# A change to a kernel

A Trainium2 kernel in raw Bass. Each change is traced through the code before it is run; then its result is given, and at the end why.

## The inputs

From the reference program:

~~~python
D_MODEL = 1024
BATCH = 1
SEQ = 256
DEPTH = 1
GRID_W = 64
CTX_LEN = 256
HEAD_DIM = 64
A_HEADS = 4
R_HEADS = 4
R_DK = 64
R_DV = 128
A_QK = A_HEADS * 2 * HEAD_DIM
A_V = A_HEADS * 2 * HEAD_DIM
R_QK = R_HEADS * R_DK
R_V = R_HEADS * R_DV
D_IN = 2 * A_QK + A_V + 2 * R_QK + 2 * R_V
D_MIX = A_V + R_V
Q_BLOCK = 128
RET_CHUNK = 128
ROPE_BASE = 10000.0
N_EXPERTS = 64
N_GROUPS = 8
TOPK_GROUPS = 4
TOP_K = 8
D_EXPERT = D_MODEL // 4
D_SHARED = D_MODEL // 4
ROUTED_SCALE = 2.5
MOE_BLOCK = 128
NORM_EPS = 1e-6
DEPTH_2 = 2
CHUNK = 64
N_EVEN = (DEPTH_2 + 1) // 2
N_ODD = DEPTH_2 // 2
DEEPNORM_ALPHA = (2.0 * DEPTH_2) ** 0.25
DEEPNORM_BETA = (8.0 * DEPTH_2) ** -0.25
D_FF = 2816
N_SUB = 3
LN_EPS = 1e-5
RMS_EPS = 1e-6
NEG_INF = -1e30
A_HEADS_2 = 8
A_HEAD_DIM = 64
A_WIDTH = A_HEADS_2 * A_HEAD_DIM
IDX_HEADS = 8
IDX_DIM = 64
TOPK_MAX = 256
SPARSE_Q_BLOCK = 32
B_HEADS = 4
B_HEAD_DIM = 128
B_WIDTH = B_HEADS * B_HEAD_DIM
CONV_K = 4
EVEN_IN = sum(EVEN_SIZES)
C_HEADS = 16
def setup_inputs(seed=0):
    out = dict(first_inputs(seed))
    for name, value in second_inputs(seed + 1).items():
        if name != "x":
            out[name + "_2"] = value
    return out
def setup_inputs(seed=0):
    import zlib
    import numpy as np
    out = dict(_drawn_inputs(seed))
    spreads = {}
    factors = {'lambda_k1': 8.0,
     'lambda_q2': 8.0,
     'mod_b_2': 3.779,
     'gdn_a_log_2': 8.0,
     'gdn_dt_bias_2': 2.959,
     'gdn_norm_g_2': 8.0,
     'mla_q_norm_g_2': 8.0,
     'mla_kv_norm_g_2': 8.0}
    for name, (base, spread) in spreads.items():
        noise = np.random.default_rng([zlib.crc32(name.encode()), seed]).standard_normal(out[name].shape)
        drawn = base * np.exp(spread * noise) if base else spread * noise
        out[name] = __import__('jax').numpy.asarray(drawn.astype(out[name].dtype))
    for name, factor in factors.items():
        out[name] = (out[name] * factor).astype(out[name].dtype)
    return out
~~~

## The kernel

This version passes the check below. Parts that the changes do not touch are left out, as marked.

~~~python
import math
from contextlib import ExitStack
import numpy as np
import concourse.bass as bass
from concourse import mybir
P = 128
D = 1024
KT = D // P
T = 256
TT = T // P
HALF = 256
N_EXP = 64
# ... lines 13 to 15 left out
SLOT = KT * HALF
# ... lines 17 to 35 left out
ADA_LATE = 16
CAP = 32
# ... lines 38 to 44 left out
FIRST_MODS = 12
DECAY_AT = (2, 4, 6)
SILU_AT = {10: (0,), 11: (1,), 12: (2, 3), 13: (4, 5)}
def step_order():
# ... lines 49 to 52 left out
    for k in kinds:
        if k == "s":
            steps.append(("second", rank["d"] - 2))
        elif k == "o":
# ... lines 57 to 72 left out
def step_blocks(step):
# ... lines 74 to 76 left out
    base = 2 * CAP if kind == "second" else 0
    return [(r + g // 2, base + CAP * (g % 2)) for g in range(4)]
# ... lines 79 to 108 left out
    for kt in range(2):
# ... lines 110 to 112 left out
    for kt in range(2):
# ... lines 114 to 138 left out
    before = np.concatenate([(kt * P + p)[:, None] < tok[None, :] for kt in range(2)], axis=1).astype(np.float32)
# ... lines 140 to 162 left out
def build(nc, A, out, h2_rows, moe_rows):
# ... lines 164 to 169 left out
    with ctx:
        sems = {}
        def S(name):
            if name not in sems:
                sems[name] = ctx.enter_context(nc.semaphore(name))
            return sems[name]
        def sb(name, shape, dt=F32):
            return ctx.enter_context(nc.sbuf_tensor(name, shape, dt))
        BIG = sb("ring", [P, 17, SLOT])
        MR = BIG[:, 0:2]
        WR = BIG[:, 2:8]
        ARENA = BIG[:, 8:17].rearrange("p a n -> p (a n)")
        XS = sb("x_streams", [P, 2, KT, T])
        H = sb("h", [P, 2, KT, T])
        SQ = sb("squares", [P, KT, T])
        HID = sb("hidden", [P, 2, 2, T])
        SIL = sb("silu_gate", [P, 2, 2, T])
# ... lines 187 to 203 left out
        PS = ctx.enter_context(nc.psum_tensor("ps", [P, 8, 512], F32))
# ... lines 205 to 210 left out
        U_IN = H[:, 0]
# ... lines 212 to 227 left out
        uses = {}
        def take(name, bank, full=None, free=None):
# ... lines 230 to 247 left out
        def plan(name, bank, full=None, free=None):
            return settle(take(name, bank, full, free))
        loads = []
        released = []
        def load(view, width, rel):
            loads.append((view, width))
            released.append(rel)
# ... lines 255 to 268 left out
        for n in range(12):
            if n < 6:
                rel = uses[f"pj{2 * n + 1}"].full
            elif n < 8:
# ... lines 273 to 289 left out
            plan(f"ha{n}", 4 + n)
        plan("hn_r", 0)
        for n in range(2):
            plan(f"hr{n}", 1 + n)
        out_loads = {}
        def plan_out(tag, w):
            out_loads[tag] = len(loads)
            for n in range(4):
                last_free = {"wout": ("x_ready", 1), "hout": ("residual", 2), "mout": ("residual", 5)}[tag]
                u = plan(f"{tag}{n}", 4 + n, free=last_free if n == 3 else None)
                load(w[n], SLOT, u.full)
        plan_out("wout", A["w_out"])
        plan("ms_second", 0)
        plan("second_row", 7)
# ... lines 304 to 317 stand in the diff
        plan("moe_tab", 7, full=("table_full", N_TABLES), free=("posted", N_TABLES))
        for i in range(N_STEPS):
            plan(f"mx{i}a", 0)
            plan(f"mx{i}b", 1)
            plan(f"mg{i}", 2 + i % 2)
            plan(f"mh{i}", 4)
            plan(f"my{i}a", 5)
            plan(f"my{i}b", 6)
        for n in range(4):
            plan(f"moe_r{n}", 4 + n, free=("x_ready", 2) if n == 3 else None)
        OVER_AT = [i for i in range(N_STEPS) if STEPS[i][0] == "over"]
        LOADED = [i for i in range(N_STEPS) if STEPS[i][0] in ("pair", "quad")]
        RUNS = {i: [j for j in (i, i + 1) if j == i or STEPS[j:j + 1] == [("second", STEPS[i][1])]] for i in LOADED}
        NEED = []
# ... lines 332 to 341 left out
        def cell(at, part, x):
            n = CELL[at, part, x]
            b = EARLY[n] if n in EARLY else (9, 11, 13, 15, 7)[ring(n)]
            return BIG[:, b:b + 2, :]
# ... lines 346 to 361 left out
        def plan_units(tag, n, gate, up, down):
# ... lines 363 to 366 left out
            for e in range(n):
                used = ("hidden_ready", unit0 + e + 1)
# ... lines 369 to 405 left out
        for a in range(ADA_LATE):
            plan_mod(("ada", a))
        for m in range(FIRST_MODS):
# ... lines 409 to 504 left out
        def wait(eng, pair):
            eng.wait_ge(S(pair[0]), pair[1])
        def slot_view(L, width, kt=KT):
# ... lines 508 to 524 left out
        ATTM = HID[:, :, :, :].rearrange("p a b t -> p (a b) t")
        RETM = U_IN[:, 4:8, :]
        MSQ = ar(13568, KT, T)
        SEL4 = ar(17664, 4, P)
        DIST = SQ[:, :, :].rearrange("p (a k) t -> p a k t", a=2)
        ADROW = [buf[0:2, a].rearrange("p b t -> p (b t)") for buf in (SIL, HID) for a in range(2)]
        free_up = cell(N_STEPS - 2, "up", 1), cell(N_STEPS - 1, "up", 0)
        ROWS = [x.rearrange("p (k n) -> p k n", k=2) for x in (
            BIG[:, 1, :], free_up[0][:, 0, :], free_up[0][:, 1, :], BIG[:, 4, :],
            BIG[:, 5, :], BIG[:, 6, :], free_up[1][:, 0, :], free_up[1][:, 1, :])]
        TOKENS = BC[:, 256:512]
        KEPT_AT = [GW[:, 0, :], GW[:, 1, :], BC[:, 0:256]]
        H2T = SQ[:, :, :].rearrange("p (t a) n -> p t (a n)", t=2)
        halves = lambda x: [x[:, 4 * b:4 * b + 4, :].rearrange("p a n -> p (a n)") for b in range(2)]
        XG = halves(AXS) + halves(U_IN)
        XGT = [MIX[:, 4 * b:4 * b + 4, :].rearrange("p a (c n) -> p a c n", c=2) for b in range(2)]
        YB = [MR[:, 0, 0:D], MR[:, 0, D:2 * D]] + halves(SQ)
# ... lines 542 to 548 stand in the diff
        DW_F = MEAN[:, 0:32].rearrange("p (l t g c) -> p l t g c", t=2, g=4, c=2)
        DW_S = K0[:, 256:256 + 4 * SORTED].rearrange("p (l t g c) -> p l t g c", t=2, g=4, c=2)
        OH = [GW[:, :, :].rearrange("p a t -> p (a t)").rearrange("p (q s) -> p q s", s=CAP),
              BC[:, :].rearrange("p (q s) -> p q s", s=CAP)]
        BEFORE = GW
        C_SLOT, C_ROW0, C_OFF, C_TIE = MC[:, 0:32], MC[:, 32:34], MC[:, 34:42], MC[0:N_EXP, 42:106]
        C_STEP, C_OWN, C_EROW, C_BLOCK = (MC[0:N_EXP, a:z] for a, z in ((106, 110), (110, 111), (111, 239), (239, 267)))
        ORD = MIX[:, 0:4, :].rearrange("p a n -> p (a n)")
        O_WANT, O_LOW, O_CAP, O_RANK, O_UNDER = (ORD[0:N_EXP, a:z] for a, z in (
            (0, SORTED), (SORTED, 2 * SORTED), (3 * SORTED, 3 * SORTED + 64), (3 * SORTED + 64, 3 * SORTED + 128),
            (3 * SORTED + 128, 3 * SORTED + 192)))
        O_OFF = ORD[:, 2 * SORTED:3 * SORTED]
        SEL, SEL_T = (ORD[0:N_EXP, a:a + SORTED] for a in (3 * SORTED + 192, 4 * SORTED + 192))
        OV_T = MIX[0:N_EXP, 4:8, :]
        EM = HID[0:N_EXP, 1].rearrange("p a t -> p (a t)")
        E_KEY, E_JUNK, E_PERM, E_SELB, E_TMPB = (EM[:, a:z] for a, z in ((0, 64), (64, 128), (128, 192), (192, 220), (224, 252)))
        E_N, E_K, E_RANK, E_CAP, E_EX, E_NOV, E_BEG, E_END, E_OFF = (EM[:, 256 + a:257 + a] for a in range(9))
        TAB = PS[:, 7, 0:2 * N_STEPS].rearrange("p (l c) -> p l c", c=2)
# ... lines 567 to 622 left out
        ROUTE_S, ROUTE_SEL, ROUTE_X, ROUTE_W, ROUTE_D, ROUTE_G = route(0), route(1), route(2), route(3), route(4), route(5)
# ... lines 624 to 636 left out
        CHKF = sb("chunk_row", [P, T])
        EXI = CHKF[0:1, 0:N_EXP].bitcast(I32)
# ... lines 639 to 646 left out
        s_sum = small(156, 4)
        s_r = small(160, 4)
        s_max2, s_sum2, s_r2 = small(164, 4), small(168, 4), small(172, 4)
        s_gc = small(176, 8)
        s_kd = small(184, 8)
        s_g = small(192, 8)
        s_beta = small(200, 8)
        s_nega = small(208, 4)
        s_slope = small(8, 4)
        s_posc = small(212, 2)
        s_chc = small(214, 2)
        g1c = small(216, 8)
        sc2 = small(224, 8)
        u_sc, u_sh = small(232, 8), small(240, 8)
# ... lines 661 to 667 stand in the diff
        def _(sp):
            for s in range(2):
                sp.dma_start(XS[:, s].rearrange("p k t -> p (k t)"), A["streams"][s]).then_inc(S("streams_in"), 16)
            sp.dma_start(K0[:, :], A["k_always"][:, :]).then_inc(S("always_in"), 16)
            def fetch(L):
                view, n = loads[L]
                if L >= SLOTS:
                    wait(sp, released[L - SLOTS])
                sp.dma_start(WR[:, L % SLOTS, 0:n], view).then_inc(S(f"weights_in{L % SLOTS}"), 16)
            def fetch_all(L0, n):
                for L in range(L0, L0 + n):
# ... lines 679 to 687 stand in the diff
                if n >= FIRST:
                    wait(sp, cell_read(n - FIRST if n < FIRST + CELLS else n - CELLS))
                for f in free:
                    wait(sp, f)
                if n >= FIRST:
                    wait(sp, cell_in(n - IN_FLIGHT))
                if part == "up":
                    half, pair = divmod(x, len(up_cells(at)) // 2)
                    cols = slice(half * SLOT, (half + 1) * SLOT)
                else:
                    pair, cols = x, slice(0, SLOT)
# ... lines 699 to 705 stand in the diff
                    else:
# ... lines 707 to 726 stand in the diff
                wait(sp, rows_out(b, len(range(b, KEPT[0], 4))))
            up_read = uses[f"mg{OVER_AT[-1]}"].full
            down_read = uses[f"my{OVER_AT[-1]}b"].full
            before_last, last = (cell_read(CELL[N_STEPS - 2, "up", 1]), cell_read(CELL[N_STEPS - 1, "up", 0]))
            read = up_read, before_last, before_last, up_read, down_read, down_read, last, last
            back = moe_rows.rearrange("(t p k) n -> t p k n", t=2, p=P)
            for c in range(8):
                wait(sp, read[c])
                k = c - c % 2
                sp.dma_start(ROWS[c], back[c % 2, :, k:k + 2, :]).then_inc(S(back_in(c)[0]), 16)
            first_units = ph["ffn0"].L0
            fetch_all(first_units, 2)
            sp.wait_ge(S("routed"), ADDED)
            fetch_all(first_units + 2, SLOTS - 2)
# ... lines 741 to 750 left out
            for n in range(4):
                sp.wait_ge(S("result_ready"), 2 * n + 2)
                sp.dma_start(out[:, 2 * n:2 * n + 2, :], X[:, 2 * n:2 * n + 2, :]).then_inc(S("out_stored"), 16)
            sp.wait_ge(S("out_stored"), 16 * 4)
        @block.tensor
        def _(pe):
# ... lines 757 to 759 left out
            def open_bank(name):
                u = uses[name]
                if u.prev is not None:
                    wait(pe, u.prev.free)
                return PS[:, u.bank]
            def full(ins, name):
                ins.then_inc(S(uses[name].full[0]), 1)
# ... lines 767 to 849 left out
            def diff_scores(u):
# ... lines 851 to 853 left out
                for m in range(2):
                    b = PS[:, uses[f"ds{u}a"].bank + m]
# ... lines 856 to 870 left out
            def ret_scores(h):
# ... lines 872 to 874 left out
                for m in range(2):
                    b = PS[:, uses[f"rs{h}a"].bank + m]
# ... lines 877 to 929 left out
            def project_out(tag, k, norm=None, halves=((0, KT),), between=None, first=None):
                for a, z in halves:
                    wait(pe, ("mix_ready", k) if z == KT else first)
                    for n in range(4):
# ... lines 934 to 938 left out
                        b = PS[:, uses[f"{tag}{n}"].bank]
# ... lines 940 to 947 left out
                        elif between:
# ... lines 949 to 965 left out
            pe.wait_ge(S("router_in"), 64)
            b = open_bank("router")
            for kt in range(KT):
                for n, (a, _) in enumerate(GROUPS):
                    if kt == a:
                        pe.wait_ge(S("h_ready"), 3 + n)
                for tt in range(TT):
                    last = mm(b[:, tt * N_EXP:(tt + 1) * N_EXP], U_IN[:, kt, tt * P:(tt + 1) * P], RW[:, kt, :],
                              start=kt == 0 and tt == 0, stop=kt == KT - 1 and tt == 1)
            full(last, "router")
            for n in range(4):
                b = open_bank(f"h2t{n}")
                tt, half = n // 2, n % 2
# ... lines 979 to 993 stand in the diff
                mm(b[:, 128:192], ONES, ROUTE_X[:, kt, :], start=kt == 0, stop=kt == 1)
            mm(b[:, 0:64], BEFORE[:, 0, 0:P], ROUTE_X[:, 0, :], start=True, stop=True)
            mm(b[:, 64:128], BEFORE[:, 0, P:2 * P], ROUTE_X[:, 0, :], start=True, stop=False)
            full(mm(b[:, 64:128], BEFORE[:, 1, P:2 * P], ROUTE_X[:, 1, :], start=False, stop=True), "rank")
            def by_expert(b, q, src):
                for tt in range(TT):
                    last = nc.tensor.transpose(b[0:N_EXP, q * T + tt * P:q * T + (tt + 1) * P], src[:, tt, :], IDN)
                return last
            pe.wait_ge(S("routed"), WEIGHED)
# ... lines 1003 to 1011 stand in the diff
                    i = 2 * k + a
                    dw = DW_F[:, i] if i < 2 else DW_S[:, i - 2]
                    for tt in range(TT):
                        for g in range(4):
# ... lines 1016 to 1023 stand in the diff
            def shared_down(kt):
                b = open_bank(f"sh_y{kt // 2}") if kt % 2 == 0 else PS[:, uses[f"sh_y{kt // 2}"].bank]
# ... lines 1026 to 1036 stand in the diff
                if name == "sel_p":
                    mm(b[:, 2 * SORTED:2 * SORTED + N_BLOCKS], C_EROW, E_SELB, start=True, stop=True)
                else:
                    wait(pe, uses["ov_d"].free)
                for tt in range(TT):
                    tok = lambda a: OV_T[:, a, tt * P:(tt + 1) * P]
                    c = tt * SORTED
                    if name == "sel_p":
                        mm(b[:, c:c + SORTED], tok(2), SEL, start=True, stop=False)
                        last = mm(b[:, c:c + SORTED], tok(3), SEL_T, start=False, stop=True)
                    else:
# ... lines 1048 to 1056 stand in the diff
            table(1)
            def gather_in(i):
                bs = [open_bank(f"mx{i}{x}") for x in "ab"]
                pe.wait_ge(S(f"rows_in{i % LOOKAHEAD}"), 16 * (i // LOOKAHEAD + 1))
                for k in range(KT):
                    last = nc.tensor.transpose(bs[k // 4][:, (k % 4) * P:(k % 4 + 1) * P], XG[i % LOOKAHEAD][:, k * P:(k + 1) * P], IDN)
                    if k % 4 == 3:
                        full(last, f"mx{i}{'ab'[k // 4]}")
            def gate_up(i):
                b = open_bank(f"mg{i}")
                for x in "ab":
                    wait(pe, uses[f"mx{i}{x}"].free)
                kind = STEPS[i][0]
                at = i - 1 if kind == "second" else i
# ... lines 1071 to 1091 left out
            def hidden_turn(i):
                b = open_bank(f"mh{i}")
                wait(pe, uses[f"mg{i}"].free)
                h = HID[:, i % 2, 0, :].rearrange("p (n m) -> p m n", m=2)
# ... lines 1096 to 1098 left out
            def down(i):
# ... lines 1100 to 1104 left out
                    ws = OVER_DOWN
                else:
                    at = i - 1 if kind == "second" else i
                    parts = [(at, "down", x) for x in range(2 if kind == "quad" else 1)]
                    for part in parts:
                        wait(pe, cell_in(CELL[part]))
                    ws = [cell(*part)[:, e, :] for part in parts for e in range(2)]
                w = [x.rearrange("p (m n) -> p m n", m=2) for x in ws]
                z = P // len(w)
                ht = HID[:, i % 2, 1, :].rearrange("p (m n) -> p m n", m=2)
                for y in range(2):
                    for m in range(2):
                        for e in range(len(w)):
                            last = mm(bs[y][z * e:z * e + z, :], ht[:, m, z * e:z * e + z],
# ... lines 1119 to 1126 stand in the diff
                    gather_in(i + 1)
                if i:
                    down(i - 1)
                for k in (2 + 2 * i, 3 + 2 * i):
                    if k < N_TABLES:
                        if k % 2 == 0:
                            pe.wait_ge(S("posted"), k)
                        table(k)
            hidden_turn(N_STEPS - 1)
            down(N_STEPS - 1)
            pe.wait_ge(S("routed"), SELECTED)
            def add_kept(n, i):
                for y in "ab":
                    wait(pe, uses[f"my{i}{y}"].free)
# ... lines 1141 to 1157 left out
            pe.wait_ge(S("routed"), ADDED)
# ... lines 1159 to 1167 left out
            def fast(banks, w, sums, turned, src, k0, half, sums_at, first=True, last=True):
                x, y = (PS[:, b, :] for b in banks)
# ... lines 1170 to 1183 left out
            def units(tag, phase, norm):
                q = ph[tag]
                def first_up():
# ... lines 1187 to 1190 left out
                    for kt in range(KT):
                        u_ready(phase, kt)
                        for L, u in parts:
                            w = slot_view(L, HALF)
                            for m in range(2):
                                ins = mm(PS[:, u.bank, m * T:(m + 1) * T], w[:, kt, m * P:(m + 1) * P], U_IN[:, kt, :],
# ... lines 1197 to 1199 left out
                def up(e):
                    for m, name in enumerate(("gate", "up")):
# ... lines 1202 to 1206 left out
                        full(fast((a, a + 1), slot_view(L, HALF), up_sums(e)[:, m], UP_T, U_IN, 0, KT // 2, q.sum0 + e),
# ... lines 1208 to 1265 left out
            def indexer():
                pe.wait_ge(S("tables_in"), 48)
                b = open_bank("hy_ik")
                for kt in range(KT):
                    last = mm(b[:, 0:T], IKW[:, kt, 0:128], U_IN[:, kt, :], start=kt == 0, stop=kt == KT - 1)
                full(last, "hy_ik")
                b = open_bank("hy_iw")
                for tt in range(TT):
                    for kt in range(KT):
                        last = mm(b[:, tt * 16:(tt + 1) * 16], U_IN[:, kt, tt * P:(tt + 1) * P], IKW[:, kt, 128:144],
# ... lines 1276 to 1286 left out
            def pair_up(names, L0, phase):
# ... lines 1288 to 1292 left out
                for kt in range(KT):
                    u_ready(phase, kt)
                    for n, b in enumerate(banks):
                        for m in range(2):
                            ins = mm(b[:, m * T:(m + 1) * T], ws[n][:, kt, m * P:(m + 1) * P], U_IN[:, kt, :],
# ... lines 1298 to 1301 left out
            def hyb_product(n, halves=range(2)):
# ... lines 1303 to 1308 left out
                b = PS[:, uses[f"hy{n}"].bank]
                for m in halves:
                    for kt in range(KT):
                        if kind == "av":
                            last = mm(b[:, m * T:(m + 1) * T], U_IN[:, kt, m * P:(m + 1) * P], w[:, kt, :],
                                      start=kt == 0, stop=kt == KT - 1)
                        else:
                            last = mm(b[:, m * T:(m + 1) * T], w[:, kt, m * P:(m + 1) * P], U_IN[:, kt, :],
# ... lines 1317 to 1327 left out
            def attention(tag, heads, scores, value, probs, att, beside=None, begun=False):
                k0 = {"dsa": 0, "mla": 8}[tag]
                def product(h):
# ... lines 1331 to 1333 left out
                    o = PS[:, uses[f"{tag}_o{h // 2}"].bank]
# ... lines 1335 to 1464 left out
            def hout_first(n, pieces):
# ... lines 1466 to 1469 left out
                b, w = PS[:, uses[f"hout{n}"].bank], slot_view(L, HALF)
# ... lines 1471 to 1529 left out
            for kt in range(KT):
                mm(b[:, 0:T], w[:, kt, 0:P], U_IN[:, kt, :], start=kt == 0, stop=kt == KT - 1)
            for kt in range(KT):
                last = mm(b[0:C_QK, T:2 * T], w[:, kt, 64:160], U_IN[:, kt, :], start=kt == 0, stop=kt == KT - 1)
# ... lines 1534 to 1598 left out
        def _(act):
# ... lines 1600 to 1602 left out
            def full(name):
                wait(act, uses[name].full)
                return PS[:, uses[name].bank]
# ... lines 1606 to 1610 left out
            go(CS[:, :, :], COLS[:, c0:c0 + 24].rearrange("p (j k) -> p j k", j=3), ACT.Silu).then_inc(S("silu_c"), 1)
# ... lines 1612 to 1630 left out
            go(C_ROW, C_ROW, ACT.Silu).then_inc(S("c_row"), 1)
# ... lines 1632 to 1647 left out
            go(C2_EARLY, C2_EARLY, ACT.Silu).then_inc(S("c_row"), 1)
            for n in range(2):
                b = full(f"rg{n}")
                freed(go(RG[:, 2 * n:2 * n + 2, :], b.rearrange("p (a n) -> p a n", a=2), ACT.Silu), f"rg{n}")
# ... lines 1652 to 1687 left out
            act.wait_ge(S("mod_used1"), ADA_LATE // 2)
# ... lines 1689 to 1698 left out
            def squares(tag):
                for n in range(4):
                    wait(act, uses[f"{tag}{n}"].free)
                    go(SQ[:, 2 * n:2 * n + 2, :], X[:, 2 * n:2 * n + 2, :], ACT.Square).then_inc(S("squared"), 1)
            squares("wout")
            wait(act, uses["wout3"].full)
            act.dma_start(ORD[:, 0:3 * SORTED + 192], A["k_order"][:, :]).then_inc(S("router_in"), 16)
            root("second", STAT)
            b = full("router")
            freed(go(ROUTE_S, b[:, 0:128].rearrange("p (t e) -> p t e", t=2), ACT.Sigmoid), "router")
            for n in range(4):
                tt, half = n // 2, n % 2
                b = full(f"h2t{n}")
                for kt in range(4):
# ... lines 1713 to 1724 stand in the diff
                    ins = go(DW_S[:, :, tt, :, c], b[:, tt * SORTED:(tt + 1) * SORTED].rearrange("p (l g) -> p l g", g=4), ACT.Copy)
                freed(ins, name)
            def xt_copy(i):
                b = full(f"mx{i}a")
                if i >= 2:
                    wait(act, uses[f"mg{i - 2}"].full)
                freed(go(XGT[i % 2][:, 0:2], b.rearrange("p (a c n) -> p a c n", a=2, c=2), ACT.Copy), f"mx{i}a")
            def silu(i):
# ... lines 1733 to 1738 stand in the diff
                if i == 2:
                    act.wait_ge(S("h2_stored"), 32)
                if i >= 4:
                    wait(act, rows_out(i % 4, i // 4))
                freed(go(YB[i % 4][:, 0:512], b, ACT.Copy), f"my{i}a")
            xt_copy(0)
            for i in range(N_STEPS):
                silu(i)
                if i + 1 < N_STEPS:
                    xt_copy(i + 1)
                if i:
                    y_copy(i - 1)
            y_copy(N_STEPS - 1)
            def units(tag):
                q = ph[tag]
                for e in range(q.n):
                    if e == 0:
                        wait(act, uses[f"{tag}_gate0"].full)
                        gate = PS[:, uses[f"{tag}_gate0"].bank]
                    else:
                        act.wait_ge(S("gate_made"), q.made0 + e)
                        gate = HID[:, 0].rearrange("p a t -> p (a t)")
                    if q.unit0 + e >= 2:
                        act.wait_ge(S("hidden_ready"), q.unit0 + e - 1)
                    go(SIL[:, e % 2].rearrange("p a t -> p (a t)"), gate, ACT.Silu).then_inc(S("silu_gate"), 1)
# ... lines 1764 to 1787 left out
            def gate_silu(n):
                b = full(f"hy{n}").rearrange("p (a t) -> p a t", a=2)
                a = 2 * (hyb_turn[n] - 1)
                freed(go(BZ[:, a:a + 2, :], b, ACT.Silu), f"hy{n}")
# ... lines 1792 to 1803 left out
            for n, kind in enumerate(hyb_slots[:BZ_AT]):
# ... lines 1805 to 1818 left out
                elif kind == "av":
                    freed(go(AV[:, :, a * P:(a + 2) * P], b, ACT.Copy), f"hy{n}")
                elif kind == "aq":
# ... lines 1822 to 1832 left out
                for c in SILU_AT.get(n, ()):
                    act.wait_ge(S("conv_done"), c + 1)
                    go(QKV[:, 2 * c:2 * c + 2, :], QKV[:, 2 * c:2 * c + 2, :], ACT.Silu).then_inc(S("qkv_silu"), 1)
# ... lines 1836 to 1946 left out
        def _(pool):
# ... lines 1948 to 1955 left out
            def mod_load(key, src):
                slot, k = mod_at[key]
                if k:
                    pool.wait_ge(S(f"mod_used{slot}"), k)
                pool.dma_start(MR[:, slot, :], src).then_inc(S(f"mod_in{slot}"), 16)
            for a in range(ADA_LATE):
# ... lines 1962 to 1967 left out
            for m in range(FIRST_MODS):
                mod_load(("first", m), A["mod_w"][0, m])
            def gather(i):
                pool.wait_ge(S("posted"), i // 2 + 1)
                if i < LOOKAHEAD:
                    pool.wait_ge(S("h2_stored"), 32)
                    wait(pool, uses["ov_p" if i < 2 else "sh_up"].full)
# ... lines 1975 to 1979 left out
            def overflow(k, kind):
                dst, w = (OVER_UP, A["exp_up"]) if kind == "up" else (OVER_DOWN, A["exp_down"])
                if k == 0:
                    pool.wait_ge(S("posted"), 2)
# ... lines 1984 to 2010 left out
            for i in range(N_STEPS):
# ... lines 2012 to 2015 left out
                if i == BLANK_AT:
                    pool.wait_ge(S("posted"), N_TABLES)
                    pool.wait_ge(S("routed"), BLANKED)
# ... lines 2019 to 2041 left out
        def _(dve):
# ... lines 2043 to 2048 left out
            def tell(ins, name, n):
                ins.then_inc(S(name), 1)
                dve.wait_ge(S(name), n)
            def full(name):
                wait(dve, uses[name].full)
                return PS[:, uses[name].bank]
# ... lines 2055 to 2058 left out
            def tt_(out_, a, b, op):
                return V.tensor_tensor(out_, a, b, op)
            def ts_(out_, a, s1, op0, s2=None, op1=None):
                if op1 is None:
                    return V.tensor_scalar(out_, a, s1, None, op0)
                return V.tensor_scalar(out_, a, s1, s2, op0, op1)
# ... lines 2065 to 2126 left out
            def mod_item(key, row, *outs):
                slot, k = mod_at[key]
                dve.wait_ge(S(f"mod_in{slot}"), 16 * (k + 1))
                w = MR[:, slot, :].rearrange("p (h n) -> p h n", h=2)
                for h, dst in enumerate(outs):
                    ins = V.scalar_tensor_tensor(out=w[:, h], in0=w[:, h], scalar=1.0, in1=row, op0=M, op1=M, accum_out=dst)
                ins.then_inc(S(f"mod_used{slot}"), 1)
# ... lines 2134 to 2137 left out
            def rope(j):
# ... lines 2139 to 2141 left out
                elif j < 8:
                    dst = DK[:, j - 4, T:2 * T]
                elif j < 10:
# ... lines 2145 to 2154 left out
            items = [("late", a) for a in range(12, ADA_LATE)] + [("first", m) for m in range(FIRST_MODS)]
            def filler():
                kind, a = items.pop(0)
                if kind == "late":
                    late(a)
                    if a == ADA_LATE - 1:
                        for slot in range(2):
                            dve.wait_ge(S(f"mod_used{slot}"), ADA_LATE // 2)
# ... lines 2163 to 2167 left out
            def diff_max(u):
# ... lines 2169 to 2172 left out
                link(V.reduce_max(s_max[:, k:k + 2], PS[:, b0:b0 + 2, :], AX))
# ... lines 2174 to 2193 left out
            def ret_weigh(h):
# ... lines 2195 to 2198 left out
                tell(stt(flat, PS[:, b0:b0 + 2, :].rearrange("p a n -> p (a n)"), 0.125, flat, M, M), "ret_weights", h + 1)
# ... lines 2200 to 2257 left out
            for slot in range(2):
                dve.wait_ge(S(f"mod_used{slot}"), (ADA_LATE + FIRST_MODS) // 2)
            link(tt_(MODC[:, 0, 0:24], MODC[:, 0, 0:24], col("mod_b0", 0, 24), AD))
            def add_products(tag, gate, base, dst):
                for kt in range(KT):
                    if kt % 2 == 0:
                        full(f"{tag}{kt // 2}")
                    ins = stt(dst[:, kt, :], y_of(kt), gate[:, kt:kt + 1], base[:, kt, :], M, AD)
# ... lines 2266 to 2275 left out
            for n, (a, z) in enumerate(GROUPS):
# ... lines 2277 to 2281 left out
                for kt in range(a, z):
                    ins = ts_(U_IN[:, kt, :], SQ[:, kt, :], sc2[:, kt:kt + 1], M, MODA[:, 8 + kt:9 + kt], AD)
# ... lines 2284 to 2286 left out
            PICK = HID[:, 1].rearrange("p a t -> p (a t)")
# ... lines 2288 to 2311 left out
            tell(ts_(ROUTE_X, ROUTE_X, -2e38, ALU.is_le), "routed", MASKED)
# ... lines 2313 to 2321 left out
            tell(ins, "routed", WEIGHED)
# ... lines 2323 to 2328 left out
            link(stt(ROUTE_G, pos, 1.0, ROUTE_X, AD, M))
            for tt in range(TT):
                ins = tt_(P1[:, 0:2, tt, :].rearrange("p l (e h) -> p l e h", h=2), twice(ROUTE_G[:, tt, 0:FIXED]),
                          C_OFF.rearrange("p (l e h) -> p l e h", l=2, h=2), SU)
            tell(ins, "routed", RANKED)
            def onehot(k):
                if k >= 2:
                    dve.wait_ge(S("table_full"), k - 1)
                want = P1[:, 2 * k:2 * k + 2].rearrange("p l t g -> p (l t g)").unsqueeze(2).to_broadcast([P, 16, CAP])
                tt_(OH[k % 2], want, over(C_SLOT, 16), ALU.is_equal).then_inc(S("onehot"), 1)
            def post(k):
                dve.wait_ge(S("table_full"), k + 1 if k < 2 else min(2 * (k // 2) + 2, N_TABLES))
                r = slice(2 * k, 2 * k + 2)
                away = s_tmp[:, 2 * (k % 2):2 * (k % 2) + 2]
                V.tensor_copy(WS[:, r], TAB[:, r, 1])
                link(ts_(away, TAB[:, r, 0], 0.5, ALU.is_lt, NOWHERE, M))
                link(stt(IDX[:, r, 0], TAB[:, r, 0], -0.75, away, AD, AD))
                tell(ts_(IDX[:, r, 1], IDX[:, r, 0], 3, ALU.arith_shift_right), "posted", k + 1)
            onehot(0)
            diag = IDN[0:N_EXP, 0:N_EXP]
            ones = ONES[0:N_EXP, 0:N_EXP]
            def total(out_, a, s1, b, op0, op1, to):
                return V.scalar_tensor_tensor(out=out_, in0=a, scalar=s1, in1=b, op0=op0, op1=op1, accum_out=to)
            count = b[0:N_EXP, 128:192]
            link(stt(E_KEY, count, 64.0, C_TIE, M, AD))
            link(total(E_JUNK, E_KEY, 1.0, diag, M, M, E_K))
            freed(total(E_JUNK, count, 1.0, diag, M, M, E_N), "rank")
            link(total(E_JUNK, E_KEY, E_K, ones, ALU.is_gt, M, E_RANK))
            dve.wait_ge(S("router_in"), 80)
            ts_(E_PERM, O_RANK, E_RANK, ALU.is_equal)
# ... lines 2359 to 2373 stand in the diff
            ts_(E_TMPB, C_BLOCK, E_END, ALU.is_lt)
            link(ts_(SEL_T, O_LOW, E_END, ALU.is_lt))
            stt(E_SELB, C_BLOCK, E_BEG, E_TMPB, ALU.is_ge, M)
            link(stt(SEL_T, O_LOW, E_BEG, SEL_T, ALU.is_ge, M))
# ... lines 2378 to 2383 stand in the diff
                          O_OFF.rearrange("p (l g) -> p l g", g=4), SU)
            link(ins)
            onehot(1)
            rows = b[:, 2 * SORTED:2 * SORTED + N_BLOCKS]
            link(ts_(s_tmp[:, 8:8 + N_BLOCKS], rows, 0.5, ALU.is_lt, NOWHERE, M))
            freed(stt(EIDX[:, :], rows, -0.75, s_tmp[:, 8:8 + N_BLOCKS], AD, AD), "sel_p")
            post(1)
            def done(ins, name):
                ins.then_inc(S(uses[name].free[0]), 1)
            def xt_copy(i):
                b = full(f"mx{i}b")
                if i >= 2:
                    wait(dve, uses[f"mg{i - 2}"].full)
                done(V.tensor_copy(XGT[i % 2][:, 2:4], b.rearrange("p (a c n) -> p a c n", a=2, c=2)), f"mx{i}b")
            def gated(i):
                dve.wait_ge(S("silu_done"), i + 1)
                b = PS[:, uses[f"mg{i}"].bank]
                done(stt(HID[:, i % 2, 0, :], SIL[:, i % 2, 0, :], WS[:, i:i + 1], b[:, HALF:2 * HALF], M, M),
                     f"mg{i}")
            def ht_copy(i):
                b = full(f"mh{i}")
                done(V.tensor_copy(HID[:, i % 2, 1, :], b[:, 0:T]), f"mh{i}")
# ... lines 2406 to 2412 left out
            def add_shared():
                for kt in range(KT):
                    b = full(f"sh_y{kt // 2}")
                    ins = stt(X[:, kt, :], b[:, (kt % 2) * T:(kt % 2 + 1) * T], MODA[:, 24 + kt:25 + kt], X[:, kt, :], M, AD)
                    if kt % 2:
                        freed(ins, f"sh_y{kt // 2}")
            def select_kept():
# ... lines 2420 to 2426 left out
                tell(ins, "routed", SELECTED)
# ... lines 2428 to 2437 left out
            for i in range(N_STEPS):
                for k in (2 * i, 2 * i + 1):
                    if i and k < N_TABLES:
                        post(k)
# ... lines 2442 to 2453 left out
                if i == BLANK_AT - 1:
                    dve.wait_ge(S(f"y_out{BLANK_AT % 4}"), 16 * (BLANK_AT // 4))
                    tell(V.memset(YB[BLANK_AT % 4], 0.0), "routed", BLANKED)
# ... lines 2457 to 2464 left out
            ins.then_inc(S("routed"), 1)
# ... lines 2466 to 2512 left out
            def combine(bank, n):
                both = PS[:, bank:bank + 2 * n, :].rearrange("p (n z) c -> p n z c", z=2)
# ... lines 2515 to 2517 left out
                dst = HID[:, 0:n].rearrange("p n a t -> p n (a t)")
# ... lines 2519 to 2525 left out
            def mods(tag, a, z):
# ... lines 2527 to 2530 left out
                if a < z == n:
                    for b in range(2):
                        slot, k = mod_at[tag, n - 1 - b]
                        dve.wait_ge(S(f"mod_used{slot}"), k + 1)
                    m = MODC[:, l, 2 * j0:2 * (j0 + n)]
                    link(tt_(m, m, col(f"mod_b{l}", 2 * j0, 2 * n), AD))
            def units(tag):
# ... lines 2538 to 2542 left out
                for e in range(q.n):
                    if e == 0:
                        right = full(f"{tag}_up0")
                    else:
# ... lines 2547 to 2549 left out
                        right = flat(HID[:, 1])
                    if 1 <= e <= q.n - 3:
                        up_weight_sums(tag, e + 2)
                    elif e == q.n - 2:
                        down_weight_sums(tag, 0)
                        down_weight_sums(tag, 1)
                    elif e == q.n - 1:
                        down_weight_sums(tag, 2)
                    dve.wait_ge(S("silu_gate"), q.unit0 + e + 1)
                    tell(tt_(HIDA[:, 2 * e:2 * e + 2, :], SIL[:, e % 2], right.rearrange("p (a t) -> p a t", a=2), M),
                         "hidden_ready", q.unit0 + e + 1)
# ... lines 2561 to 2589 left out
            def new_input(k, src, rinv, mean=None):
                bias = mean is not None
                row = full(rinv)[:, 0:T]
                for n, (a, z) in enumerate(GROUPS):
                    if bias and n >= 2:
                        row_taken(tt_(AXS[:, a:z], AXS[:, a:z], over(PS[:, uses[mean].bank, 0:T], z - a), AD), mean, z)
                    row_taken(tt_(AXS[:, a:z], src[:, a:z], over(row, z - a), M), rinv, z)
                    for kt in range(a, z):
                        ins = ts_(U_IN[:, kt, :], AXS[:, kt, :], n_a[:, kt:kt + 1], M, n_b[:, kt:kt + 1], AD)
                    tell(ins, "u_ready", 4 * k + n + 1)
                if k in FFN_OF:
                    turn(FFN_OF[k], 0, U_IN, UP_T)
# ... lines 2602 to 2610 left out
            def layer_norm(k, tag, ytag):
# ... lines 2612 to 2616 left out
                def product(kt):
                    y = HID[:, 0, kt % 2, :] if ffn and kt < 6 else y_of(kt)
# ... lines 2619 to 2832 left out
            for n in range(2):
                freed(tt_(four(KBG, n), flat(QKV[:, 4 + 2 * n:6 + 2 * n, :]), PS[:, uses[f"gd_b{n}"].bank], M), f"gd_b{n}")
# ... lines 2835 to 2858 left out
            for l in range(1, 7):
# ... lines 2860 to 2863 left out
                for n in range(2):
                    wait(dve, uses[f"gu{l}_{n}"].full)
                    if l < 6:
                        b = full(f"gd{l}_{n}")
                        freed(tt_(four(GD, n), four(GD, n), b, SU), f"gd{l}_{n}")
                        freed(tt_(four(GU, n), four(GU, n), PS[:, uses[f"gu{l}_{n}"].bank], SU), f"gu{l}_{n}")
                    else:
                        b = PS[C_UP, uses[f"gu{l}_{n}"].bank, 0:T].rearrange("p (a t) -> p a t", a=4)
# ... lines 2872 to 2960 left out
def layouts(inputs):
# ... lines 2962 to 2987 left out
    out["shared_up"] = np.stack([natural(g["shared_w1"][0]), natural(g["shared_w3"][0])], axis=2).transpose(
        1, 0, 2, 3).reshape(P, 2 * SLOT)
    out["shared_down"] = by_rows(g["shared_w2"][0], np.arange(D))
# ... lines 2991 to 3025 left out
~~~

## The check

Each version is built for the chip and then run in the instruction-level simulator with its race detector on. The run must end, and the outputs must be finite and agree with the reference within bounds. A version can fail by a data race, a semaphore race, a deadlock, NaN or inf, wrong values, a read of memory that it has not written, or a refusal by the build. The simulator fills memory that was never written with NaN and refuses most reads of bytes that still belong to an earlier tile. The race detector takes semaphore waits and drains, with what follows from them, as order. Queue order serves between TensorE's matmuls and transposes, except in the row-tile case below; on another engine it does not order a compute instruction's write after an earlier compute instruction's read, whatever the distance. It also counts as data races, when nothing orders them, two engines on one PSUM bank and 32-partition quadrant, reads included; two matmuls from different row tiles of one tiling mode into one bank and quadrant; and two Pool instructions in which different Q7 cores both read or both write the same 16 partitions, the cores being counted from each operand's start partition. A wait on an engine's compute instruction covers its earlier compute instructions. Most reads of SBUF or PSUM bytes last written under another tensor's name are refused, padding included.

## Change 1, to the kernel above

~~~diff
--- before.py
+++ after.py
@@ -304,14 +304,14 @@
         plan("router", 1, free=("router_sigmoid", 1))
         for n in range(4):
             plan(f"h2t{n}", 3 + n)
-        plan("sh_gate", 2, free=("hidden_ready", 1))
+        plan("sh_gate", 2, free=("silu_gate", 1))
         plan("rank", 1)
         plan("ov_d", 7)
-        plan("sh_up", 0, free=("hidden_ready", 1))
+        plan("sh_up", 3, free=("hidden_ready", 1))
         plan("ov_p", 1)
-        plan("ov_c", 7)
+        plan("ov_c", 4)
         for n in range(4):
-            plan(f"sh_y{n}", 3 + n, full=("units_down", 1))
+            plan(f"sh_y{n}", 3 + n, full=("units_down", n + 1))
         plan("sel_p", 0)
         plan("sel_d", 2)
         plan("sel_w", 1)
@@ -542,7 +542,7 @@
         OVER_UP = [BIG[:, 1 + 2 * e:3 + 2 * e, :].rearrange("p a n -> p (a n)") for e in range(2)]
         OVER_DOWN = [BIG[:, 5 + e, :] for e in range(2)]
         SH_UP = BIG[:, 2:4, :].rearrange("p a n -> p (a n)").rearrange("p (k g n) -> p k g n", k=KT, g=2)
-        SH_DOWN = BIG[:, 4, :].rearrange("p (k n) -> p k n", k=2)
+        SH_DOWN = BIG[:, 0, :].rearrange("p (k n) -> p k n", k=2)
         C_ROW = AACC[:, :, :].rearrange("p a n -> p (a n)")
         C2_EARLY = SIL[:, :, :, :].rearrange("p a b t -> p (a b t)")
         P1 = RR[:, 0:8 * N_STEPS].rearrange("p (l t g) -> p l t g", t=2, g=4)
@@ -661,7 +661,7 @@
         ei_c = small(248, 1)
         y_of = lambda kt: PS[:, 4 + kt // 2, (kt % 2) * T:(kt % 2 + 1) * T]
         pi32 = float(np.float32(math.pi))
-        MASKED, WEIGHED, RANKED, SORTED_, CHOSEN, BLANKED, SELECTED, ADDED = range(1, 9)
+        MASKED, WEIGHED, RANKED, SORTED_, LISTED, CHOSEN, BLANKED, SELECTED, ADDED = range(1, 10)
         ROOT = {n: k + 1 for k, n in enumerate(["first", "heads_a", "heads_r", "second", "third", "ln0", "l2_q", "l2_k", "delta", "ln1", "ln2", "ln3", "latent", "ln4", "ln5"])}
         block = ctx.enter_context(nc.Block())
         @block.sync
@@ -679,9 +679,9 @@
                     fetch(L)
             fetch_all(L_ADA, 20)
             fetch_all(out_loads["wout"], 4)
-            def shared(name, dst, slots):
-                for slot in slots:
-                    wait(sp, released[18 + slot])
+            def shared(name, dst, *free):
+                for f in free:
+                    wait(sp, f)
                 sp.dma_start(dst, A[name]).then_inc(S(f"{name}_in"), 16)
             def base(n, *free):
                 at, part, x = NEED[n]
@@ -699,7 +699,7 @@
                 src = A[f"exp_{part}"]
                 rank = STEPS[at][1] + 2 * pair
                 if rank >= FIXED:
-                    sp.wait_ge(S("posted"), 1)
+                    sp.wait_ge(S("routed"), LISTED)
                 for e in range(2):
                     if rank < FIXED:
                         rows = src[rank + e, :, cols]
@@ -707,20 +707,20 @@
                         who = sp.value_load(EXI[0:1, rank + e:rank + e + 1], min_val=0, max_val=N_EXP - 1)
                         rows = src[bass.ds(who, 1), :, cols].rearrange("e p n -> p (e n)")
                     sp.dma_start(cell(at, part, x)[:, e, :], rows).then_inc(S(cell_in(n)[0]), 16)
-            shared("shared_up", BIG[:, 2:4, :].rearrange("p a n -> p (a n)"), (0, 1))
+            shared("shared_up", BIG[:, 2:4, :].rearrange("p a n -> p (a n)"), released[18], released[19])
             base(0, uses["do3"].full, ("ret_weights", 4))
             base(1, uses["ro3"].full)
             base(2, ("mix_ready", 1))
             base(3)
-            shared("shared_down", BIG[:, 4, :], (2,))
+            shared("shared_down", BIG[:, 0, :], ("mod_used0", (ADA_LATE + FIRST_MODS) // 2))
             base(4, released[23])
             base(7, released[21], released[22])
             for n in range(4):
                 wait(sp, uses[f"h2t{n}"].free)
             for tt in range(TT):
                 sp.dma_start(h2_rows[tt * P:(tt + 1) * P, :], H2T[:, tt, :]).then_inc(S("h2_stored"), 16)
-            base(5, ("posted", 1), uses["sh_up"].full)
-            base(6, ("units_down", 1))
+            base(5, uses["sh_up"].full)
+            base(6, released[20])
             for n in range(FIRST, len(NEED)):
                 base(n)
             for b in range(4):
@@ -979,15 +979,15 @@
                 for q in range(4):
                     last = nc.tensor.transpose(b[:, q * P:(q + 1) * P], U_IN[:, 4 * half + q, tt * P:(tt + 1) * P], IDN)
                 full(last, f"h2t{n}")
-            def shared_up(g, name):
-                b = open_bank(name)
-                for m in range(2):
-                    for kt in range(KT):
-                        last = mm(b[:, m * T:(m + 1) * T], SH_UP[:, kt, g, m * P:(m + 1) * P], U_IN[:, kt, :],
-                                  start=kt == 0, stop=kt == KT - 1)
-                full(last, name)
+            def shared_up(g, name, m, a=0, z=KT):
+                b = open_bank(name) if m == 0 and a == 0 else PS[:, uses[name].bank]
+                for kt in range(a, z):
+                    last = mm(b[:, m * T:(m + 1) * T], SH_UP[:, kt, g, m * P:(m + 1) * P], U_IN[:, kt, :],
+                              start=kt == 0, stop=kt == KT - 1)
+                if m == 1 and z == KT:
+                    full(last, name)
             pe.wait_ge(S("shared_up_in"), 16)
-            shared_up(0, "sh_gate")
+            shared_up(0, "sh_gate", 0)
             pe.wait_ge(S("routed"), MASKED)
             b = open_bank("rank")
             for kt in range(TT):
@@ -1003,9 +1003,7 @@
             b = open_bank("ov_d")
             by_expert(b, 0, ROUTE_D)
             full(by_expert(b, 1, ROUTE_W), "ov_d")
-            shared_up(1, "sh_up")
-            pe.wait_ge(S("routed"), RANKED)
-            full(by_expert(open_bank("ov_p"), 0, ROUTE_G), "ov_p")
+            shared_up(0, "sh_gate", 1, 0, KT // 2)
             def table(k):
                 pe.wait_ge(S("onehot"), k + 1)
                 for a in range(2):
@@ -1016,8 +1014,11 @@
                             last = mm(TAB[32 * g:32 * g + 32, i, :], OH[k % 2][:, 8 * a + 4 * tt + g, :], dw[:, tt, g, :],
                                       start=tt == 0, stop=tt == 1)
                 last.then_inc(S("table_full"), 1)
+            open_bank("moe_tab")
+            table(0)
+            full(by_expert(open_bank("ov_p"), 0, ROUTE_G), "ov_p")
+            shared_up(0, "sh_gate", 1, KT // 2, KT)
             b = open_bank("ov_c")
-            table(0)
             pe.wait_ge(S("routed"), SORTED_)
             mm(b[0:1, 192:256], C_OWN, E_PERM, start=True, stop=True)
             full(mm(b[0:N_EXP, 128:129], O_UNDER, E_NOV, start=True, stop=True), "ov_c")
@@ -1026,11 +1027,10 @@
                 for m in range(2):
                     last = mm(b[:, (kt % 2) * T:(kt % 2 + 1) * T], SH_DOWN[:, m, kt * P:(kt + 1) * P], HID[:, 0, m, :],
                               start=m == 0, stop=m == 1)
-                return last
-            pe.wait_ge(S("hidden_ready"), 1)
-            pe.wait_ge(S("shared_down_in"), 16)
-            for kt in range(4):
-                shared_down(kt)
+                if kt % 2:
+                    full(last, f"sh_y{kt // 2}")
+            for m in range(2):
+                shared_up(1, "sh_up", m)
             pe.wait_ge(S("routed"), CHOSEN)
             for name, q in (("sel_p", 2), ("sel_d", 0), ("sel_w", 1)):
                 b = open_bank(name)
@@ -1048,9 +1048,10 @@
                         mm(b[:, c:c + SORTED], tok(q), SEL, start=True, stop=False)
                         last = mm(b[:, c:c + SORTED], tok(q), SEL_T, start=False, stop=True)
                 full(last, name)
-            for kt in range(4, KT):
-                last = shared_down(kt)
-            last.then_inc(S("units_down"), 1)
+            pe.wait_ge(S("hidden_ready"), 1)
+            pe.wait_ge(S("shared_down_in"), 16)
+            for kt in range(2):
+                shared_down(kt)
             for name in ("sel_d", "sel_w"):
                 wait(pe, uses[name].free)
             pe.wait_ge(S("posted"), 1)
@@ -1119,8 +1120,12 @@
                                       w[e][:, m, y * 512:(y + 1) * 512], start=m == 0, stop=m == 1)
                     full(last, f"my{i}{'ab'[y]}")
             gather_in(0)
+            shared_down(2)
             for i in range(N_STEPS):
                 gate_up(i)
+                if i == 0:
+                    for kt in range(3, KT):
+                        shared_down(kt)
                 if i:
                     hidden_turn(i - 1)
                 if i + 1 < N_STEPS:
@@ -1713,12 +1718,12 @@
                     dst = H2T[:, tt, :].rearrange("p (l k h) -> p k h l", l=8, k=8)[:, 4 * half + kt]
                     ins = go(dst, b[:, kt * P:(kt + 1) * P].rearrange("p (h l) -> p h l", l=8), ACT.Copy)
                 freed(ins, f"h2t{n}")
-            b = full("sh_gate")
-            go(SIL[:, 0].rearrange("p a t -> p (a t)"), b, ACT.Silu).then_inc(S("silu_gate"), 1)
             b = full("ov_d")
             freed(go(OV_T[:, 0:2, :], b[0:N_EXP, :].rearrange("p (a t) -> p a t", a=2), ACT.Copy), "ov_d")
             b = full("ov_p")
             freed(go(OV_T[:, 2, :], b[0:N_EXP, 0:T], ACT.Copy), "ov_p")
+            b = full("sh_gate")
+            go(SIL[:, 0].rearrange("p a t -> p (a t)"), b, ACT.Silu).then_inc(S("silu_gate"), 1)
             for c, name in enumerate(("sel_d", "sel_w")):
                 b = full(name)
                 for tt in range(TT):
@@ -1733,6 +1738,8 @@
                 b = full(f"mg{i}")
                 if i >= 2:
                     wait(act, uses[f"mg{i - 2}"].free)
+                elif i == 0:
+                    act.wait_ge(S("hidden_ready"), 1)
                 go(SIL[:, i % 2, 0, :], b[:, 0:HALF], ACT.Silu).then_inc(S("silu_done"), 1)
             def y_copy(i):
                 b = full(f"my{i}a")
@@ -2359,15 +2366,10 @@
             link(total(E_JUNK, O_RANK, E_RANK, O_CAP, ALU.is_equal, M, E_CAP))
             link(tt_(E_EX, E_N, E_CAP, SU))
             tell(total(E_JUNK[:, 0:4], C_STEP, E_EX, ones[:, 0:4], ALU.is_lt, M, E_NOV), "routed", SORTED_)
+            post(0)
             ts_(SEL, O_WANT, E_RANK, ALU.is_equal)
-            flat2 = lambda x: x.rearrange("p a t -> p (a t)")
-            dve.wait_ge(S("silu_gate"), 1)
-            b = full("sh_up")
-            tell(tt_(flat2(HID[:, 0]), flat2(SIL[:, 0]), b, M), "hidden_ready", 1)
-            dve.wait_ge(S("table_full"), 1)
             b = full("ov_c")
-            ts_(EXI[0:1, :], b[0:1, 192:256], 0.25, AD)
-            post(0)
+            tell(ts_(EXI[0:1, :], b[0:1, 192:256], 0.25, AD), "routed", LISTED)
             V.tensor_copy(E_BEG, b[0:N_EXP, 128:129])
             freed(tt_(E_END, b[0:N_EXP, 128:129], E_NOV, AD), "ov_c")
             link(stt(E_OFF, E_BEG, 2.0 * CAP, E_CAP, M, SU))
@@ -2378,6 +2380,10 @@
             wait(dve, uses["ov_p"].free)
             link(ts_(OV_T[:, 3, :], OV_T[:, 2, :], 0.5, ALU.is_gt, E_OFF, M))
             tell(tt_(OV_T[:, 3, :], OV_T[:, 3, :], OV_T[:, 2, :], AD), "routed", CHOSEN)
+            flat2 = lambda x: x.rearrange("p a t -> p (a t)")
+            dve.wait_ge(S("silu_gate"), 1)
+            b = full("sh_up")
+            tell(tt_(flat2(HID[:, 0]), flat2(SIL[:, 0]), b, M), "hidden_ready", 1)
             b = full("sel_p")
             for tt in range(TT):
                 ins = tt_(P1[:, 2:, tt, :], b[:, tt * SORTED:(tt + 1) * SORTED].rearrange("p (l g) -> p l g", g=4),
~~~

### Trace

1. Inventory, in diff order.
 - Plan: `sh_gate` is freed by `silu_gate` 1. `sh_up` moves from bank 0 to 3 and `ov_c` from 7 to 4. `sh_y0..3` become full at `units_down` 1..4.
 - `SH_DOWN` moves from BIG slot 4 to BIG slot 0.
 - `LISTED` = 5 is inserted, so CHOSEN..ADDED become 6..9.
 - SP: `shared` takes explicit waits, the `EXI` load waits on LISTED, and bases 5 and 6 have new waits.
 - PE: gate/up is split by half and kt, the RANKED wait is gone, `table(0)` is earlier, and shared down is split as 0-1, 2 and 3-7.
 - ACT: the shared Silu follows the `ov_p` copy, and `silu(0)` gains a wait.
 - DVE: `post(0)` is earlier, LISTED is announced, and the shared product follows CHOSEN.

2. Bank chains, as the plan prints them.
 - Bank 3: h2t0, sh_up, sh_y0, mg1. Bank 4: h2t1, ov_c, sh_y1, mh0.
 - Bank 5: h2t2, sh_y2, my0a. Bank 6: h2t3, sh_y3, my0b.
 - Bank 7: second_row, ov_d, moe_tab. Bank 2: sh_gate, sel_d, mg0. Bank 0: ms_second, sel_p, mx0a.
 - `open_bank` waits on `u.prev.free`. The new `open_bank("moe_tab")` therefore waits for the ACT `ov_d` copies before `table(0)` writes bank 7. `sh_gate` has one printed reader, ACT's Silu, whose increment is now its free.

3. Does splitting `sh_gate` damage its sums? m=0 runs kt 0..7 and closes. m=1 runs kt 0..3, then the table goes to bank 7 and the `ROUTE_G` transposes to bank 1, then kt 4..7 follow. `start` is true only at kt=0. The Trainium skill's PSUM page says a first matmul clears bits in its own bank and written quadrants; no such matmul hits bank 2 in between. The m=0 data survives that clear because only bits are cleared. `full` fires only at m=1, z=8.

4. Does removing `pe.wait_ge(S("routed"), RANKED)` expose `ROUTE_G`? DVE tells RANKED and waits before `onehot(0)`. `table(0)` waits for `onehot` ≥ 1 before the transpose is issued. That wait closes it.

5. Early `post(0)` waits for `table_full` ≥ 1, and PE can reach it without anything that DVE does later. It reads TAB steps 0 and 1, then tells `posted` 1. PE waits for `posted` 1 before `table(1)`, so bank 7 has no overlap. `ov_c` in bank 4 is read after its full, and `sh_y1` opens only after `ov_c` is freed.

6. What did `posted` 1 cover that it no longer covers? The `EXI` write now carries LISTED, and SP waits on that before `value_load`. The SEL write precedes LISTED and CHOSEN; PE waits for CHOSEN. Gathers 0 and 1 still wait for `ov_p` full, while 2 and 3, into U_IN, wait for `sh_up` full, after all gate/up reads. The `routed` increments come from DVE in order 1, 2, 3, 4, 5, 6, and the waits are symbolic.

7. Ring space. WR slot s is BIG 2+s. Load 20 is slot 2, or BIG 4, covered by `released[20]`. `sh_up` full releases BIG 2:4, and SP has waited for it at base 5 before base 6. BIG 1 at base 5: DVE waited both `mod_used` counts long before `onehot(0)`, and `sh_up` full follows `onehot(0)`. The exact `EARLY` map is left out; the overflow views suggest pairs 1:3 and 3:5, and both are covered by these waits.

8. `SH_DOWN` in BIG 0 waits for `mod_used0` ≥ (16+12)/2 = 14, the same count DVE waits for as the end of first use. `YB[0]` and `YB[1]` are the two 1024-element halves of the same slot. PE reads SH_DOWN through kt=7 in i=0; `down(0)` runs at i=1. Both writers of YB[0] follow `my0` fulls, later than those reads in PE completion order. YB[1] comes later still. The overlap closes.

9. Cycle in the reordered middle? PE issues gate, table, ov_p, ov_c and up, then waits CHOSEN. DVE needs ov_c and the ACT copy of ov_p for CHOSEN, and ACT copies ov_p before its shared Silu. Then DVE uses SIL and `sh_up`, both produced before PE's CHOSEN wait. `sel_p` needs no product; `sel_d` needs `silu_gate` 1. No cycle appears here.

10. Shared down by hand. kt 0,1 fill sh_y0, count 1. kt 2 opens sh_y1 after `gather_in(0)`; kt 3 completes it after `gate_up(0)`, count 2. kt 5 gives 3, kt 7 gives 4. `add_shared` waits 1, 2, 3, 4. Later uses of `units_down`, if any, are left out.

11. Is HID safe? Shared down reads `HID[:, 0, m, :]`, m=0,1. `gated(0)` writes `HID[:, 0, 0, :]` after `silu_done` 1, which follows mg0 full only, and mg0 full now precedes kt 3..7. `ht_copy(0)` follows mh0 full, at i=1, and is safe. For `gated(0)` the order needs `add_shared`, which waits for count 4, earlier on DVE. `add_shared` must also follow `xt_copy(0)`, since `gate_up(0)` waits mx0b free. The calls are in lines left out. A place between the two satisfies both, and no printed line contradicts it.

12. `silu(0)` overwrites SIL[:, 0, 0] after `hidden_ready` 1, so the shared product has read it. xt_copy(0) overwrites ORD after mx0 full, behind the sel matmuls.

13. Forecast: no printed line yields a fault. The riskiest new access is `gated(0)` writing HID while shared down kt 3..7 reads it; it is closed only by `add_shared`'s waits for `sh_y` full, whose call position is not printed. The riskiest mostly printed one, SH_DOWN beneath YB[0], is closed by `my0` full. A pass is the likelier result, with a race or deadlock around `add_shared` as the remaining doubt.

Verdict before the run: it passes the check (chance of passing: 68 in 100).

### Result

The version passed the check. It also gave the right result on a Trainium2 chip.

## Why change 1 passed

A near version deadlocked:

~~~text
DeadlockException: Deadlock detected!
simulate(): machine quiescent with 25 timeline(s) still parked — deadlock:
  core 0 I-12835: parked on SemWait { wait: SyncWait { sync_type: semaphore, id: 111, ant_name: Some("bank2_full"), wait_mode: sem_ge_imm, wait_value: Some(12), wait_reg: None }, receive_overhead_ns: 8 }
  core 0 I-128: parked on SemWait { wait: SyncWait { sync_type: semaphore, id: 130, ant_name: Some("bank3_full"), wait_mode: sem_ge_imm, wait_value: Some(14), wait_reg: None }, receive_overhead_ns: 0 }
[cut]
~~~

From that version to this one:

~~~diff
--- before.py
+++ after.py
@@ -310,5 +310,5 @@
         plan("sh_up", 3, free=("hidden_ready", 1))
         plan("ov_p", 1)
-        plan("ov_c", 7)
+        plan("ov_c", 4)
         for n in range(4):
             plan(f"sh_y{n}", 3 + n, full=("units_down", n + 1))
@@ -1015,8 +1015,9 @@
                                       start=tt == 0, stop=tt == 1)
                 last.then_inc(S("table_full"), 1)
-            b = open_bank("ov_c")
+            open_bank("moe_tab")
             table(0)
             full(by_expert(open_bank("ov_p"), 0, ROUTE_G), "ov_p")
             shared_up(0, "sh_gate", 1, KT // 2, KT)
+            b = open_bank("ov_c")
             pe.wait_ge(S("routed"), SORTED_)
             mm(b[0:1, 192:256], C_OWN, E_PERM, start=True, stop=True)
@@ -1718,10 +1719,10 @@
                     ins = go(dst, b[:, kt * P:(kt + 1) * P].rearrange("p (h l) -> p h l", l=8), ACT.Copy)
                 freed(ins, f"h2t{n}")
-            b = full("sh_gate")
-            go(SIL[:, 0].rearrange("p a t -> p (a t)"), b, ACT.Silu).then_inc(S("silu_gate"), 1)
             b = full("ov_d")
             freed(go(OV_T[:, 0:2, :], b[0:N_EXP, :].rearrange("p (a t) -> p a t", a=2), ACT.Copy), "ov_d")
             b = full("ov_p")
             freed(go(OV_T[:, 2, :], b[0:N_EXP, 0:T], ACT.Copy), "ov_p")
+            b = full("sh_gate")
+            go(SIL[:, 0].rearrange("p a t -> p (a t)"), b, ACT.Silu).then_inc(S("silu_gate"), 1)
             for c, name in enumerate(("sel_d", "sel_w")):
                 b = full(name)
~~~

The tightest place is the split of the shared gate product. PE issues `shared_up(0, "sh_gate", 1, 0, KT // 2)`, then `open_bank("moe_tab")`, and finishes `sh_gate` only after `table(0)` and `ov_p`. The previous use of bank 7 is `ov_d`, whose free comes from the ACT copies. ACT therefore has to reach `b = full("ov_d")` before it blocks on `b = full("sh_gate")`. The new ACT order does that: `ov_d`, `ov_p`, then `sh_gate`.

The near version had ACT take `sh_gate` first. Its PE stopped at `open_bank("ov_c")`, where `ov_c` was planned on bank 7 behind `ov_d`, before the second half of the gate. ACT waited for the gate's full, and PE waited for the `ov_d` free that sat behind ACT's wait. The parked wait on `bank2_full` fits ACT, since `sh_gate` is on bank 2. The one on `bank3_full` is likely a waiter for `sh_up`, held up behind PE. The message does not name the engines, and it is cut.

The rule comes from the code's in-order waits. Moving `ov_c` to bank 4 and taking the new PE lines, but keeping ACT's old order, would leave the cycle, because `open_bank("moe_tab")` waits on the same `ov_d` free (not run).

The trace in hindsight. The forecast was right. Step 9 decided it, but only partly: it noted that ACT copies `ov_p` before its Silu and left out `ov_d` before `sh_gate`, the order that breaks the cycle. Step 2 had the wait of `moe_tab` on `ov_d`, and the two were never joined.

Step 11 is false in "which follows mg0 full only": `silu(0)` also waits for `hidden_ready` 1, as step 12 says.

Step 7 guessed the left-out `EARLY` map, and steps 11 and 13 rested on the left-out place of `add_shared`. The pass settles both for the checker: no race or deadlock there. The chip run gave the right result too.

To carry over. When a matmul group is split around other work that opens a bank, check that the engine freeing that bank does not first wait, in its own program order, for the split group's full signal.
